# A change to a kernel

A Trainium2 kernel in raw Bass. Each change is traced through the code before it is run; then its result is given, and at the end why.

## The inputs

From the reference program:

~~~python
D_MODEL = 1024
BATCH = 1
SEQ = 256
DEPTH = 1
D_MIX = D_MODEL
D_CONF = D_MIX // 4
D_ATT = D_MIX // 4
D_SC = D_MIX // 4
D_POOL = D_MIX - D_CONF - D_ATT - D_SC
HEAD_DIM = 64
N_ATT_HEADS = D_ATT // HEAD_DIM
CONF_KERNEL = 31
SC_KERNEL = 3
POOL_WINDOWS = (2, 4, 8, 16)
N_POOL_GROUPS = len(POOL_WINDOWS)
POOL_GROUP_DIM = D_POOL // N_POOL_GROUPS
D_FF = 4 * D_MODEL
D_PLE = 256
Q_BLOCK = 128
EPS = 1e-6
SPLITS = (2 * D_CONF, D_ATT, D_ATT, D_ATT, N_ATT_HEADS, D_SC, D_SC, D_SC, D_POOL)
D_IN = sum(SPLITS)
SPLIT_IDX = tuple(int(s) for s in np.cumsum(SPLITS)[:-1])
DEPTH_2 = 2
N_EVEN = (DEPTH_2 + 1) // 2
N_ODD = DEPTH_2 // 2
ROPE_THETA = 10000.0
MLA_HEADS = 8
MLA_Q_LORA = 384
MLA_KV_LORA = 256
MLA_NOPE = 64
MLA_ROPE = 32
MLA_V = 64
DIFF_HEADS = 4
DIFF_HD = 64
DIFF_V = 2 * DIFF_HD
A_IN = MLA_Q_LORA + MLA_KV_LORA + MLA_ROPE + 2 * DIFF_HEADS * 2 * DIFF_HD + DIFF_HEADS * DIFF_V
A_MIX = MLA_HEADS * MLA_V + DIFF_HEADS * DIFF_V
SSM_HEADS = 8
def setup_inputs(seed=0):
    out = dict(first_inputs(seed))
    for name, value in second_inputs(seed + 1).items():
        if name != "x":
            out[name + "_2"] = value
    return out
def setup_inputs(seed=0):
    import zlib
    import numpy as np
    out = dict(_drawn_inputs(seed))
    spreads = {}
    factors = {'b_forget': 8.0,
     'conf_ln_g': 2.872,
     'conf_ln_b': 7.677,
     'pool_scale': 2.773,
     'g_ple_pre': 5.235,
     'a_q_norm_2': 8.0,
     'a_kv_norm_2': 8.0,
     'a_lq1_2': 5.757,
     'a_lk1_2': 200.0,
     'a_subln_2': 9.11,
     's_conv_b_2': 6.762,
     's_d_2': 200.0,
     's_norm_2': 39.65,
     'h_g_norm_2': 72.714,
     'h_lower_bound_2': 8.0,
     'norm_ffn_2': 5.936,
     'a_lq2_2': 5.433,
     'a_lk2_2': 4.901,
     's_dt_bias_2': 8.0,
     's_a_log_2': 8.0}
    for name, (base, spread) in spreads.items():
        noise = np.random.default_rng([zlib.crc32(name.encode()), seed]).standard_normal(out[name].shape)
        drawn = base * np.exp(spread * noise) if base else spread * noise
        out[name] = jnp.asarray(drawn.astype(out[name].dtype))
    for name, factor in factors.items():
        out[name] = (out[name] * factor).astype(out[name].dtype)
    return out
~~~

## The kernel

This version passes the check below. Parts that the changes do not touch are left out, as marked.

~~~python
from contextlib import ExitStack
import numpy as np
import concourse.bass as bass
from concourse import mybir
ALU = mybir.AluOpType
ACT = mybir.ActivationFunctionType
F32 = mybir.dt.float32
F32R = mybir.dt.float32r
BF16 = mybir.dt.bfloat16
I32 = mybir.dt.int32
AX = mybir.AxisListType.X
EPS = 1e-6
LAMBDA0 = 0.8 - 0.6 * float(np.exp(-0.3 * 0))
NEG = -1e30
NRAW = 3
# ... lines 16 to 58 left out
    def up(self, name, *step):
        s, by = STEPS_OF.get(name, name), 16 if name.startswith("dma") else 1
        n = self.now.get(s, 0) + by
        self.now[s] = n
        assert self.value.setdefault((name, step), n) == n, (name, step)
        return self.semaphore(s), by
    def at(self, name, *step):
        return self.semaphore(STEPS_OF.get(name, name)), self.value[name, step] if self.filled else 1
# ... lines 67 to 74 left out
HALF = (slice(0, 512), slice(512, 1024))
def tokens(tb):
    return slice(128 * tb, 128 * tb + 128)
def program(nc, D, out):
    with ExitStack() as ctx:
# ... lines 80 to 87 left out
        up, at = tally.up, tally.at
        ps = [ctx.enter_context(nc.psum_tensor(f"ps{i}", [128, 512], F32)) for i in range(8)]
        cst = sb("cst", [128, C_N])
        prm = sb("prm", [128, P_N])
        rows = sb("rows", [128, 2, 1024])
# ... lines 93 to 97 left out
        hs = sb("hs", [128, 2, 1024])
# ... lines 99 to 104 left out
        fh = sb("fh", [128, 3, 512], F32R)
        fl = sb("fl", [128, 3, 512], F32R)
# ... lines 107 to 111 left out
        st = sb("st", [128, 96])
# ... lines 113 to 217 left out
        S = {}
# ... lines 219 to 229 left out
        UP, DOWN = {}, {}
# ... lines 231 to 253 left out
        def raw_of(i):
            return raw[i % NRAW][:, 0:slots[i][1] * slots[i][2]]
        def high_of(i):
            return wh[i % NW][:, 0:slots[i][1] * slots[i][2]]
# ... lines 258 to 262 left out
        ACC = {1: ((6, 0), (7, 2)), 2: ((6, 0), (3, 1)), 3: ((7, 2), (3, 1)), 4: ((4, 2), (7, 3)), 5: ((7, 1), (0, 2)),
# ... lines 264 to 266 left out
        LAST = {1: S["out"][0], 2: DOWN["ff"][15], 3: S["gate"][3], 4: S["aout"][1], 5: DOWN["f0"][10], 6: S["sout"][3],
                7: DOWN["f1"][10]}
        def sums_ready(n, tb, half):
            return at("pe_slot", LAST[n]) if (tb, half) == (1, 1) else at("pe_sums", n, tb, half)
# ... lines 271 to 289 left out
        def tensor(e):
            def mm(o, a, b, start, stop):
                return e.matmul(o, a, b, start=start, stop=stop, skip_group_check=True)
            def mm3(o, a, al, b, bl, start, stop):
                mm(o, a, b, start, False)
                mm(o, al, b, False, False)
                return mm(o, a, bl, False, stop)
            def turn(o, x):
                return e.transpose(o, x, C(C_ID))
            def weight(i):
                return [y.rearrange("p (k n) -> p k n", k=slots[i][1]) for y in (high_of(i), low_of(i))]
            def feat(i, o):
                wH, wL = weight(i)
                kt, nt = slots[i][1], slots[i][2] // 128
# ... lines 304 to 314 left out
            def feat_parts(i, banks):
                wH, wL = weight(i)
                kt = slots[i][1]
# ... lines 318 to 327 left out
            def tok(i, outs, tb, k0=0, first=True, final=True, x=(xh, xl), x_low=None):
                wH, wL = weight(i)
                kt, s = slots[i][1], tokens(tb)
# ... lines 331 to 359 left out
            def project_half(n, sl, i, tb, half, x_low=None):
                s, c, o = tokens(tb), HALF[half], ps[ACC[n][tb][half]][:, :]
                wH, wL = weight(sl[i])
# ... lines 363 to 375 left out
            def project_end(n, sl, tb, half, order, x_low=None):
                s, c, o = tokens(tb), HALF[half], ps[ACC[n][tb][half]][:, :]
                for i in order[2:]:
                    wH, wL = weight(sl[i])
# ... lines 380 to 406 left out
            def first_mixer():
# ... lines 408 to 418 left out
                wH, wL = weight(S["a"])
# ... lines 420 to 543 left out
            def ffn(l):
                ups, down, n, gated = UP[l], DOWN[l], len(DOWN[l]), l != "ff"
# ... lines 546 to 560 left out
                def down_end(tb, half):
                    for j in range(n - 3, n):
                        wH, wL = weight(down[j])
                        if (tb, half) == (0, 0):
                            e.wait_ge(*halves_ready(down[j]))
                            e.wait_ge(*at("dve_hidden_low", l, j))
                        for k in range(2):
                            c = slice(256 * k + 128 * tb, 256 * k + 128 * tb + 128)
                            d = mm3(ps[ACC[s_next][tb][half]][:, :], fh[:, j % 3, c], fl[:, j % 3, c], wH[:, k, HALF[half]],
                                    wL[:, k, HALF[half]], False, j == n - 1 and k == 1)
                        if (tb, half) == (1, 1):
                            d.then_inc(*up("pe_slot", down[j]))
                    if (tb, half) != (1, 1):
                        d.then_inc(*up("pe_sums", s_next, tb, half))
                def down_end_blocks():
                    for j in range(n - 3, n):
                        wH, wL = weight(down[j])
                        if gated and j == n - 2:
                            norm_turn(s_next, 0)
                        for half in range(2):
                            for k in range(2):
                                c = slice(256 * k + 128, 256 * k + 256)
                                d = mm3(ps[ACC[s_next][1][half]][:, :], fh[:, j % 3, c], fl[:, j % 3, c], wH[:, k, HALF[half]],
                                        wL[:, k, HALF[half]], False, j == n - 1 and k == 1)
                            if (j, half) == (n - 1, 0):
                                d.then_inc(*up("pe_sums", s_next, 1, 0))
                        d.then_inc(*up("pe_slot", down[j]))
# ... lines 588 to 642 left out
                            e.wait_ge(*at("dve_head_low", l, 1, 4 if j - 3 < 3 else 6))
                        down_block(j - 3, 0)
                        down_block(j - 3, 1)
                for half in range(2):
                    down_end(0, half)
# ... lines 648 to 655 stand in the diff
                d = tok(S["proj"], [(ps[bank[0][c]][:, :], HALF[c]) for c in range(2)], 0, x=phl)
                d.then_inc(*up("pe_proj"))
                norm_turn(2, 0)
                tok(S["proj"], [(ps[bank[1][c]][:, :], HALF[c]) for c in range(2)], 1, x=phl)
                e.wait_ge(*at("act_xh", 2, 0, 1))
# ... lines 661 to 673 left out
            def wide(n, names, banks):
                todo = [(name, i) for name in names for i in range(2)]
                e.wait_ge(*at("act_xh", n, 0, 1))
                for tb in range(2):
                    for name, i in todo:
                        if (tb, name, i) == (0, *todo[-1]):
                            norm_turn(n, 1)
                        d = tok(S[name][i], [(ps[banks[name][tb]][:, :], slice(0, 512))], tb, 4 * i, i == 0, i == 1,
# ... lines 682 to 686 left out
            def attention():
# ... lines 688 to 690 left out
                for i in range(4):
                    for tb in range(2):
                        tok(S["lat"][i], [(ps[lb[tb][c]][:, 0:336], slice(336 * c, 336 * c + 336)) for c in range(2)], tb, 2 * i,
# ... lines 694 to 805 left out
                wH, wL = weight(S["ukv"])
# ... lines 807 to 817 left out
                d.then_inc(*up("pe_slot", S["ukv"]))
# ... lines 819 to 1011 left out
        def scalar(e):
            squares = []
            def square(step, src, acc, scale):
                i, n = len(squares) % 2, src.shape[1]
                if len(squares) >= 2:
                    e.wait_ge(*at("act_square", *squares[-2]))
                squares.append(step)
                e.activation(junk[:, 512 * i:512 * i + n], src, ACT.Square, scale=scale, accum_out=acc).then_inc(
                    *up("act_square", *step))
            high = [0]
            def highs(upto):
                while high[0] <= min(upto, len(slots) - 1):
                    i = high[0]
                    e.wait_ge(*at(f"dma_raw{i % NRAW}", i))
                    if i >= NW:
                        e.wait_ge(*at("pe_slot", i - NW))
                    e.activation(high_of(i), raw_of(i), ACT.Copy).then_inc(*up("act_high", i))
                    high[0] += 1
            def norm_high(n, tb):
                for c in range(2):
                    e.wait_ge(*at("dve_xf", n, tb, c))
                    e.activation(xh[:, 4 * c:4 * c + 4, tokens(tb)], xf[:, 4 * c:4 * c + 4, tokens(tb)], ACT.Copy).then_inc(
                        *up("act_xh", n, tb, c))
            def part_high(t0, t1, tb, step):
                e.activation(xh[:, t0:t1, tokens(tb)], xf[:, t0:t1, tokens(tb)], ACT.Copy).then_inc(*up("act_part_high", *step))
            def norm_squares(n, tb):
                for c in range(2):
                    if n == 0:
                        e.wait_ge(*at(f"dma_h{tb}"))
                    else:
                        e.wait_ge(*at("dve_h", n, tb, c))
                    square(("norm", n, tb, c), h[:, tb, HALF[c]], st[:, 3 * tb + c:3 * tb + c + 1], 1.0 / 32)
            def post_squares(n, tb):
                for c in range(2):
                    if n < 3:
                        e.wait_ge(*sums_ready(n, tb, c))
                        src = ps[ACC[n][tb][c]][:, :]
                    else:
                        e.wait_ge(*at("dve_embed", tb, c))
                        src = e0[:, tb, HALF[c]]
                    square(("post", n, tb, c), src, st[:, 6 + 3 * tb + c:7 + 3 * tb + c], 1.0 / 32)
            def softplus(who, x, a, u, w, l, between=None):
# ... lines 1054 to 1057 left out
                if between:
                    between()
                e.wait_ge(*at("dve_softplus", who, "1+u"))
                e.wait_ge(*at("act_square", *squares[-1]))
# ... lines 1062 to 1066 left out
                if k == 0:
                    e.wait_ge(*at("dve_glu", 1))
                if k >= 7:
                    e.wait_ge(*at("pool_tap", k - 6))
                e.activation(cacc[:, 1, :] if k == 0 else tap_ring[:, k % 6, :], upad[:, 1, k:k + 256], ACT.Identity,
                             scale=P("dw", TAPS + k)).then_inc(*up("act_tap", k))
# ... lines 1073 to 1087 stand in the diff
                e.wait_ge(*at("dma_cst"))
                for i, (o, c) in enumerate(((idb, C_ID), (mab, C_MA), (mtb, C_MT))):
                    e.activation(o[:, :], C(c), ACT.Copy).then_inc(*up("act_masks", i))
                e.wait_ge(*at("pe_slot", S["b"]))
                e.activation(sg, ps[5][:, :], ACT.Sigmoid).then_inc(*up("act_sigmoid"))
                highs(5)
# ... lines 1094 to 1097 left out
                R = slice(0, 36)
# ... lines 1099 to 1103 left out
                e.wait_ge(*at("pe_slot", S["q"]))
                for i in range(2):
                    r = slice(64 * i, 64 * i + 64)
                    e.activation(qm.rearrange("p (t i) n -> p t i n", i=2)[r, :, i, :],
                                 ps[7][r, :].rearrange("p (t n) -> p t n", t=2), ACT.Copy, scale=0.125).then_inc(*up("act_q", i))
                taps(10, 12)
                e.wait_ge(*at("pe_slot", S["k"]))
                e.activation(kT, ps[0][:, :].rearrange("p (t n) -> p t n", t=2), ACT.Copy).then_inc(*up("act_k"))
                highs(7)
                e.wait_ge(*at("pe_slot", S["v"]))
                e.activation(vs, ps[1][:, :].rearrange("p (t n) -> p t n", t=2), ACT.Copy).then_inc(*up("act_v"))
                taps(12, 14)
                e.wait_ge(*at("pe_slot", S["p"]))
                e.activation(pv, ps[2][:, :].rearrange("p (t n) -> p t n", t=2), ACT.Copy).then_inc(*up("act_pool_v"))
                highs(8)
                taps(14, 17)
                e.wait_ge(*at("pe_slot", S["h"]))
                e.activation(hsb, ps[3][:, :], ACT.Copy).then_inc(*up("act_short_h"))
                highs(9)
                taps(17, 19)
                for t in range(2):
                    e.wait_ge(*at("pe_band", t))
                    for i in range(2):
                        r = slice(64 * i, 64 * i + 64)
                        e.activation(dT[r, t, :], ps[(5, 4)[t]][r, 256 * i:256 * i + 256], ACT.Copy).then_inc(
                            *up("act_pool_diff", 2 * t + i))
                def forget_exp(i):
                    c, o = 64 + 6 * i, ps[(6, 7, 1, 5)[i]]
                    e.wait_ge(*at("dve_forget_max", i, 1))
                    for q, (lo, hi) in enumerate(((0, 128), (128, 384))):
                        e.activation(Pf[:, i, lo:hi], o[:, lo:hi], ACT.Exp, bias=st[:, c + q:c + q + 1],
                                     accum_out=st[:, c + 2 + q:c + 3 + q]).then_inc(*up("act_forget_exp", i, q))
                def forget_turned(i):
# ... lines 1137 to 1139 left out
                    e.activation(PTf[:, i % 3, :], ps[(4, 5, 5, 4)[i]][:, 0:384], ACT.Copy).then_inc(*up("act_forget_turned", i))
                def forget_out(i):
                    r = slice(64 * (i % 2), 64 * (i % 2) + 64)
                    e.wait_ge(*at("pe_forget_mixed", i))
                    e.activation(xf[r, 2 + i // 2, :], ps[(1, 3, 5, 1)[i]][r, 0:256], ACT.Copy).then_inc(
                        *up("act_forget_out", i))
                def forget_probs(i):
                    c = 64 + 6 * i
                    e.wait_ge(*at("dve_forget_inverse", i))
                    for q, (lo, hi) in enumerate(((0, 128), (128, 384))):
# ... lines 1150 to 1171 left out
                e.wait_ge(*at("pe_slot", S["sb"]))
# ... lines 1173 to 1198 left out
                e.activation(xf[:, 0:2, :], ps[3][:, :].rearrange("p (t n) -> p t n", t=2), ACT.Copy).then_inc(
# ... lines 1200 to 1212 left out
            def ffn(l):
                ups, down, n, gated = UP[l], DOWN[l], len(DOWN[l]), l != "ff"
                head, s = HEADS[l], NORM[l]
                def head_block(tb):
                    e.wait_ge(*(at("pe_slot", ups[head - 1][-1]) if tb else at("pe_head", l)))
# ... lines 1218 to 1220 left out
                def head_turned(tb, t0, m, b):
                    e.wait_ge(*at("pe_head_turned", l, tb, t0))
                    e.activation(f6[:, t0 % 6:t0 % 6 + m, tokens(tb)], ps[b][:, 0:128 * m].rearrange("p (k n) -> p k n", k=m),
                                 ACT.Copy).then_inc(*up("act_head_high", l, tb, t0))
# ... lines 1225 to 1238 left out
                else:
# ... lines 1240 to 1242 left out
                    e.wait_ge(*at("pe_slot", down[0]))
                    head_turned(0, 6, 2, 4)
                    head_turned(1, 6, 2, 5)
                for j in range(head, n):
# ... lines 1247 to 1254 left out
                    if j >= 3:
                        e.wait_ge(*at("pe_slot", down[j - 3]))
                    e.activation(fh[:, j % 3, :], fb[:, j % 2, :], ACT.Copy).then_inc(*up("act_hidden_high", l, j))
                    if l == "ff" and j == n - 4:
                        e.wait_ge(*at("dma_pT"))
                        e.activation(phl[0][:, :, :], pT, ACT.Copy).then_inc(*up("act_p_high"))
                highs(down[n - 1] + 1)
            def gate():
                def embed(tb):
                    e.wait_ge(*(at("pe_slot", S["proj"]) if tb else at("pe_proj")))
                    for c in range(2):
                        e.activation(e0[:, tb, HALF[c]], ps[((4, 5), (6, 0))[tb][c]][:, :], ACT.Copy).then_inc(
                            *up("act_embed", tb, c))
                def sigmoids(tb):
                    for c in range(2):
                        e.wait_ge(*sums_ready(3, tb, c))
                        e.activation(sgm[:, tb, HALF[c]], ps[ACC[3][tb][c]][:, :], ACT.Sigmoid).then_inc(*up("act_gate", tb, c))
# ... lines 1272 to 1292 left out
            def attention():
# ... lines 1294 to 1358 left out
                e.wait_ge(*at("pe_slot", S["dv"][1]))
                for tb in range(2):
                    e.activation(dvs[:, tb, :], ps[(3, 1)[tb]][:, :], ACT.Copy).then_inc(*up("act_dv", tb))
# ... lines 1362 to 1366 left out
                for i in range(2):
                    e.wait_ge(*at("pe_slot", S["uq"][i]))
                    e.wait_ge(*at("pe_latent_turned", 1, 1))
                    e.wait_ge(*at("dve_rope_read", "k", 1))
                    for tb in range(2):
                        v = ps[((7, 5), (6, 3))[tb][i]][:, 0:384].rearrange("p (a b) -> p a b", a=4)
                        o = qf[:, tb, 384 * i:384 * i + 384].rearrange("p (a b) -> p a b", a=4)
                        e.activation(o[:, :, 0:64], v[:, :, 0:64], ACT.Copy).then_inc(*up("act_q_latent", i, tb))
# ... lines 1375 to 1377 left out
                e.wait_ge(*at("pe_slot", S["ukv"]))
                for tb in range(2):
                    kv = kf[:, tb, :].rearrange("p (a b) -> p a b", a=8)
                    e.activation(kv[:, :, 0:64], ps[(7, 6)[tb]][:, :].rearrange("p (a b) -> p a b", a=8), ACT.Copy).then_inc(
                        *up("act_k_latent", tb))
                    e.activation(vm[:, tb, :], ps[(4, 5)[tb]][:, :], ACT.Copy).then_inc(*up("act_v_latent", tb))
                tick(6, do)
                for c in range(2):
                    for j, o in enumerate((qT, kT2)):
                        for tb in range(2):
                            e.wait_ge(*at("pe_qk_turned", j, tb, c))
                            e.activation(o[0:96, 4 * c:4 * c + 4, tokens(tb)],
                                         ps[((0, 7), (4, 6))[tb][j]][0:96, :].rearrange("p (k n) -> p k n", k=4),
                                         ACT.Copy).then_inc(*up("act_qk_turned", j, tb, c))
# ... lines 1392 to 1423 left out
            def between():
                norm_squares(5, 0)
                highs(S["z"][1])
                norm_high(5, 0)
                highs(S["hi"][0])
                norm_squares(5, 1)
                highs(S["hi"][1])
            def recurrent():
# ... lines 1432 to 1435 left out
                def z_silu(tb):
                    e.wait_ge(*(at("pe_slot", S["z"][1]) if tb else at("pe_wide", "z")))
                    e.activation(sz[:, tb, :], ps[(3, 4)[tb]][:, :], ACT.Silu).then_inc(*up("act_z", tb))
                def hi_copy(tb):
                    e.wait_ge(*(at("pe_slot", S["hi"][1]) if tb else at("pe_wide", "hi")))
                    e.activation(hiv[:, tb, :], ps[(7, 1)[tb]][:, :], ACT.Copy).then_inc(*up("act_hi", tb))
# ... lines 1442 to 1451 left out
                for i in range(2):
                    v = ps[3 + i][:, :].rearrange("p (t n) -> p t n", t=2)
                    e.wait_ge(*at("pe_slot", S["hf"][i]))
# ... lines 1455 to 1463 left out
                for i in range(4):
                    e.wait_ge(*at("pe_slot", S["xbc"][i]))
                    e.activation(xf[:, 2 * i:2 * i + 2, :], ps[XBC_BANK[i]][:, :].rearrange("p (t n) -> p t n", t=2),
                                 ACT.Copy).then_inc(*up("act_xbc", i))
# ... lines 1468 to 1471 left out
                def queries(i):
                    e.wait_ge(*at("pe_slot", S["hq"][i]))
# ... lines 1474 to 1494 left out
                e.activation(ST2, ps[7][:, :].rearrange("p (h n) -> p h n", h=4), ACT.Copy).then_inc(*up("act_between"))
# ... lines 1496 to 1504 left out
                def state_squares(tb):
                    e.wait_ge(*at("dve_state_gated", tb))
                    for g in range(2):
                        square(("state", tb, g), xs[:, tb, 256 * g:256 * g + 256], st[:, 2 * tb + g:2 * tb + g + 1], 1.0)
# ... lines 1509 to 1511 left out
                for tb in range(2):
                    e.wait_ge(*(at("pe_slot", S["hg"][1]) if tb else at("pe_hg")))
# ... lines 1514 to 1528 left out
                norm_squares(6, 0)
# ... lines 1530 to 1532 left out
                norm_squares(6, 1)
                highs(UP["f1"][1][1])
            first_mixer()
            ffn("ff")
            gate()
            attention()
            ffn("f0")
# ... lines 1540 to 1551 stand in the diff
                while low[0] <= min(upto, len(slots) - 1):
                    i = low[0]
                    e.wait_ge(*at("act_high", i))
                    e.tensor_tensor(low_of(i), raw_of(i), high_of(i).bitcast(F32), ALU.subtract).then_inc(*up("dve_lo", i))
                    low[0] += 1
            def low_half(i, half):
                n = slots[i][1] * slots[i][2] // 2
                c = slice(n * half, n * half + n)
                assert i == low[0]
                if half == 0:
                    e.wait_ge(*at("act_high", i))
                d = e.tensor_tensor(low_of(i)[:, c], raw_of(i)[:, c], high_of(i)[:, c].bitcast(F32), ALU.subtract)
# ... lines 1564 to 1566 left out
            def low_part(t0, t1, tb):
                s = tokens(tb)
                return e.tensor_tensor(xl[:, t0:t1, s], xf[:, t0:t1, s], xh[:, t0:t1, s].bitcast(F32), ALU.subtract)
            def gained(t0, m, tb, bank, gain):
                return e.tensor_tensor(xf[:, t0:t0 + m, tokens(tb)], ps[bank][:, 0:128 * m].rearrange("p (k n) -> p k n", k=m),
                                       gain.unsqueeze(2).to_broadcast([128, m, 128]), ALU.mult)
            def norm_mean(n, tb):
# ... lines 1574 to 1582 stand in the diff
                norm_mean(n, tb)
                norm_scale(n, tb)
            def norm_columns(n, tb):
                for c in range(2):
                    e.wait_ge(*at("pe_turned", n, tb, c))
                    gained(4 * c, 4, tb, TURN[n][tb][c], GAIN[n][:, 4 * c:4 * c + 4]).then_inc(*up("dve_xf", n, tb, c))
# ... lines 1589 to 1595 left out
            def post_rows(n, tb, between=None):
                if n == 3:
                    for c in range(2):
                        e.wait_ge(*at("act_gate", tb, c))
                        e.tensor_tensor(e0[:, tb, HALF[c]], e0[:, tb, HALF[c]], sgm[:, tb, HALF[c]], ALU.mult).then_inc(
                            *up("dve_embed", tb, c))
                if between:
                    between()
                r = st[:, 8 + 3 * tb:9 + 3 * tb]
                e.wait_ge(*at("act_square", "post", n, tb, 1))
                e.tensor_scalar(r, st[:, 6 + 3 * tb:7 + 3 * tb], st[:, 7 + 3 * tb:8 + 3 * tb], EPS, ALU.add, ALU.add).then_inc(
                    *up("dve_mean", "post", n, tb))
                if tb == 0:
                    e.wait_ge(*at(*ROW_READY[n]))
                for c in range(2):
                    x = e0[:, tb, HALF[c]] if n == 3 else ps[ACC[n][tb][c]][:, :]
                    e.tensor_tensor(hs[:, tb, HALF[c]], x, ROW[n][:, HALF[c]], ALU.mult).then_inc(*up("dve_post", n, tb, c))
                e.wait_ge(*at("pool_rstd", "post", n, tb))
                for c in range(2):
                    e.wait_ge(*at("dve_post", n, tb, c))
                    e.scalar_tensor_tensor(h[:, tb, HALF[c]], hs[:, tb, HALF[c]], r, h[:, tb, HALF[c]], ALU.mult,
                                           ALU.add).then_inc(*up("dve_h", n, tb, c))
            def residual(n, tb):
                for c in range(2):
                    e.wait_ge(*sums_ready(n, tb, c))
                    e.tensor_tensor(h[:, tb, HALF[c]], h[:, tb, HALF[c]], ps[ACC[n][tb][c]][:, :], ALU.add).then_inc(
                        *up("dve_h", n, tb, c))
            def softplus(who, x, a, u, w, l, between=None):
                e.wait_ge(*at("act_softplus", who, "exp"))
                e.tensor_scalar(w, u, 1.0, None, ALU.add).then_inc(*up("dve_softplus", who, "1+u"))
                e.wait_ge(*at("dve_softplus", who, "1+u"))
                e.tensor_scalar(a, w, -1.0, None, ALU.add).then_inc(*up("dve_softplus", who, "kept"))
                e.wait_ge(*at("dve_softplus", who, "kept"))
                e.tensor_tensor(a, u, a, ALU.subtract).then_inc(*up("dve_softplus", who, "lost"))
                if between:
                    between()
# ... lines 1632 to 1635 left out
                e.tensor_tensor(a, a, l, ALU.add).then_inc(*up("dve_softplus", who, "mended"))
                e.wait_ge(*at("dve_softplus", who, "mended"))
                e.scalar_tensor_tensor(x, x, 0.0, a, ALU.max, ALU.add).then_inc(*up("dve_softplus", who, "y"))
            QB = ((0, 128), (128, 384))
            def first_mixer():
                def taps(a, b):
                    o = cacc[:, 0, :]
                    for k in range(a, b):
                        x, w = upad[:, 0, k:k + 256], P("dw", k)
                        if k == 0:
                            e.wait_ge(*at("dve_glu", 0))
                            e.tensor_scalar(o, x, w, None, ALU.mult).then_inc(*up("dve_tap", k))
# ... lines 1648 to 1655 stand in the diff
                    norm_columns_low(0, tb)
                for t in range(2):
                    x, y, z = (z.rearrange("p (k n) -> p k n", k=8)[:, :, 128 * t:128 * t + 128]
                               for z in (raw_of(0), high_of(0), low_of(0)))
                    e.wait_ge(*(at("act_high", 0) if t else at("act_first_high")))
                    e.tensor_tensor(z, x, y.bitcast(F32), ALU.subtract).then_inc(*(up("dve_lo", 0) if t else up("dve_first_low")))
# ... lines 1662 to 1670 left out
                R, F4, G4 = slice(0, 36), slice(0, 4), slice(32, 36)
                fx, fa, fu, fw = (ft[R, i, :] for i in range(4))
                e.wait_ge(*at("pe_forget"))
                e.tensor_scalar(fx, ps[6][R, 0:256], P("bf")[R], -1.0, ALU.add, ALU.mult).then_inc(
# ... lines 1675 to 1685 left out
                e.tensor_tensor_scan(fa, fu, fx, 0.0, ALU.mult, ALU.add).then_inc(*up("dve_forget_sum"))
# ... lines 1687 to 1698 left out
                def forget_max(i):
                    e.wait_ge(*at("pe_forget_logits", i))
                    for q, (lo, hi) in enumerate(QB):
# ... lines 1702 to 1725 left out
                e.wait_ge(*at("pe_slot", S["c"]))
# ... lines 1727 to 1735 left out
                for t in range(2):
                    for k in (1, 2):
                        e.wait_ge(*(at("act_short_tap", t) if k == 1 else at("dve_short_tap", t, k - 1)))
                        e.scalar_tensor_tensor(scv[:, t, :], cpad[:, t, k:k + 256], P("sc", 3 * t + k), scv[:, t, :], ALU.mult,
                                               ALU.add).then_inc(*up("dve_short_tap", t, k))
                e.wait_ge(*at("pe_slot", S["sb"]))
# ... lines 1742 to 1771 left out
            def ffn(l):
                ups, down, n, gated = UP[l], DOWN[l], len(DOWN[l]), l != "ff"
# ... lines 1774 to 1792 left out
                def add_parts(j, which, x, banks):
                    e.wait_ge(*at("pe_slot", ups[j][which]))
                    for t in range(2):
                        e.tensor_reduce(x[:, j % 2, 256 * t:256 * t + 256], ps[banks[t]][:, :].rearrange("p (a b) -> p b a", a=2),
                                        AX, ALU.add).then_inc(*up("dve_sum", l, j, which, t))
# ... lines 1798 to 2037 left out
            def between():
                e.tensor_tensor(st[:, 12:16], P("lb1", 0, 4), P("lb0", 0, 4), ALU.subtract).then_inc(*up("dve_bound"))
                residual(5, 0)
                norm_rows(5, 0)
                norm_columns(5, 0)
                norm_columns_low(5, 0)
                lows(S["z"][1])
                residual(5, 1)
                lows(S["hi"][0])
                norm_mean(5, 1)
                lows(S["hi"][1])
                norm_scale(5, 1)
            def recurrent():
# ... lines 2051 to 2069 left out
                for i in range(2):
                    for t in (2 * i, 2 * i + 1):
                        e.wait_ge(*at("act_forget", i))
                        e.tensor_scalar(G[:, t, :], G[:, t, :], st[:, 16 + t:17 + t], st[:, 8 + t:9 + t], ALU.mult,
                                        ALU.add).then_inc(*up("dve_forget_gate", t))
# ... lines 2075 to 2082 left out
                def conv(i):
                    e.wait_ge(*at("act_xbc", i))
                    for t in (2 * i, 2 * i + 1):
                        e.tensor_scalar(xb[:, t, :], xf[:, t, :], P("cw", 4 * t + 3), None, ALU.mult).then_inc(
                            *up("dve_conv_tap", t, 3))
                        for k in (2, 1):
                            e.wait_ge(*at("dve_conv_tap", t, k + 1))
                            e.scalar_tensor_tensor(xb[:, t, 3 - k:256], xf[:, t, 0:253 + k], P("cw", 4 * t + k),
                                                   xb[:, t, 3 - k:256], ALU.mult, ALU.add).then_inc(*up("dve_conv_tap", t, k))
                        e.wait_ge(*at("dve_conv_tap", t, 1))
                        e.scalar_tensor_tensor(xb[:, t, 3:256], xf[:, t, 0:253], P("cw", 4 * t), xb[:, t, 3:256], ALU.mult,
                                               ALU.add).then_inc(*up("dve_conv", t))
                e.wait_ge(*at("act_log_forget"))
                e.wait_ge(*at("dve_ones"))
                for t in range(4):
                    e.tensor_tensor_scan(G[:, t, :], ones, lg[:, t, :], 0.0, ALU.mult, ALU.add).then_inc(*up("dve_decay_sum", t))
# ... lines 2099 to 2149 left out
                def state_gated(tb):
# ... lines 2151 to 2156 left out
                    e.tensor_tensor(y, y, ps[(7, 1)[tb]][:, :], ALU.add).then_inc(*up("dve_state_sum", tb))
# ... lines 2158 to 2160 left out
                def state_mean(tb):
                    e.wait_ge(*at("act_square", "state", tb, 1))
                    e.tensor_scalar(st[:, 4 + 2 * tb:6 + 2 * tb], st[:, 2 * tb:2 * tb + 2], 1.0 / 256, EPS, ALU.mult,
                                    ALU.add).then_inc(*up("dve_mean", "state", tb))
# ... lines 2165 to 2175 left out
                def gated_mean(tb):
                    e.wait_ge(*at("act_gated_square", tb))
                    e.tensor_reduce(st[:, 20 + 4 * tb:24 + 4 * tb], ov[:, tb, :].rearrange("p (a b) -> p a b", a=4), AX,
                                    ALU.add).then_inc(*up("dve_gated_sum", tb))
                    e.wait_ge(*at("dve_gated_sum", tb))
                    e.tensor_scalar(st[:, 28 + 4 * tb:32 + 4 * tb], st[:, 20 + 4 * tb:24 + 4 * tb], 1.0 / 128, EPS, ALU.mult,
                                    ALU.add).then_inc(*up("dve_mean", "gated", tb))
# ... lines 2183 to 2242 left out
                residual(6, 0)
                norm_rows(6, 0)
                norm_low(6, 0)
                residual(6, 1)
                lows(UP["f1"][0][1])
                norm_mean(6, 1)
                lows(UP["f1"][1][0])
                norm_scale(6, 1)
                lows(UP["f1"][1][1])
            first_mixer()
            ffn("ff")
            gate()
            attention()
            ffn("f0")
# ... lines 2257 to 2275 stand in the diff
                e.tensor_tensor(x, x, P("mhalf", 0, x.shape[1]), ALU.pow).then_inc(*up("pool_rstd", *step))
            def norm_rstd(n, tb):
                rstd(st[:, 3 * tb + 2:3 * tb + 3], "norm", n, tb)
            def post_rstd(n, tb):
                rstd(st[:, 8 + 3 * tb:9 + 3 * tb], "post", n, tb)
            for i, x in enumerate((wf, wpb, upad, qm, cpad, NCt, CQ)):
# ... lines 2282 to 2290 left out
            e.wait_ge(*at("act_high", 3))
            e.dma_start(band, D["band"]).then_inc(*up("dma_band"))
            e.dma_start(wpw, D["w_conf_pw"].rearrange("(k p) n -> p k n", p=128)).then_inc(*up("dma_pw"))
            for g in range(4):
                r = slice(64 * (g % 2), 64 * (g % 2) + 64)
                e.dma_start(wpb[r, g // 2, r], D["w_pool"][g]).then_inc(*up("dma_wp", g))
            e.dma_start(rows[:, 0, :], D["g_mix_post"].partition_broadcast(128)).then_inc(*up("dma_row0", 0))
            e.dma_start(rows[:, 1, :], D["g_mlp_post"].partition_broadcast(128)).then_inc(*up("dma_row1", 0))
            e.dma_start(srow[:, :], D["srow"].partition_broadcast(128)).then_inc(*up("dma_srow"))
            for k in range(1, TAPS):
# ... lines 2301 to 2303 left out
                e.tensor_tensor(cacc[:, 1, :], cacc[:, 1, :], tap_ring[:, k % 6, :], ALU.add).then_inc(*up("pool_tap", k))
# ... lines 2305 to 2308 left out
            e.dma_start(rows[:, 0, :], D["g_ple_post"].partition_broadcast(128)).then_inc(*up("dma_row0", 1))
# ... lines 2310 to 2316 left out
            e.dma_start(rows[:, 1, :], D["norm_final_2"].partition_broadcast(128)).then_inc(*up("dma_row1", 1))
# ... lines 2318 to 2356 left out
                    norm_rstd(n, tb)
        def sync(e):
            for tb in range(2):
                e.dma_start(h[:, tb, :], D["x"][tokens(tb), :]).then_inc(*up(f"dma_h{tb}"))
            e.dma_start(prm[:, :], D["prm"]).then_inc(*up("dma_prm"))
            e.dma_start(cst[:, 0:128], D["cst"][:, 0:128]).then_inc(*up("dma_ident"))
# ... lines 2363 to 2374 stand in the diff
        block = ctx.enter_context(nc.Block())
        @block.sync
        def _(e):
            sync(e)
        @block.tensor
        def _(e):
# ... lines 2381 to 2390 left out
def constants():
# ... lines 2392 to 2401 left out
    for dim, at in ((32, 0), (64, 32)):
        inv = (f(1) / np.power(f(10000.0), np.arange(0, dim, 2, dtype=f) / f(dim))).astype(f)
        ang = (pos[:, None] * inv[None, :]).astype(f)
        for tb in range(2):
# ... lines 2406 to 2411 left out
    for g, w in enumerate((2, 4, 8, 16)):
# ... lines 2413 to 2416 left out
    for n, m in enumerate(LEVELS):
# ... lines 2418 to 2421 left out
def kernel(**inputs):
# ... lines 2423 to 2431 left out
    for name, src in (("g_mix_pre", a["g_mix_pre"][0]), ("g_mlp_pre", a["g_mlp_pre"][0]), ("g_ple_pre", a["g_ple_pre"][0]),
# ... lines 2433 to 2437 left out
        put(name, tiles(src))
    for name, src in (("dw", a["w_conf_dw"][0]), ("sc", a["w_sc"][0]), ("cw", a["s_conv_w_2"][0])):
# ... lines 2440 to 2469 left out
~~~

## The check

Each version is built for the chip and then run in the instruction-level simulator with its race detector on. The run must end, and the outputs must be finite and agree with the reference within bounds. A version can fail by a data race, a semaphore race, a deadlock, NaN or inf, wrong values, a read of memory that it has not written, or a refusal by the build. The simulator fills memory that was never written with NaN and refuses most reads of bytes that still belong to an earlier tile.

## Change 1, to the kernel above

~~~diff
--- before.py
+++ after.py
@@ -648,8 +648,17 @@
                 if l != "f1":
                     down_end_blocks()
                 else:
-                    for half in range(2):
-                        down_end(1, half)
+                    down_end(1, 0)
+                    for j in range(n - 3, n):
+                        wH, wL = weight(down[j])
+                        for q in ((slice(0, 512),) if j < n - 1 else (slice(0, 256), slice(256, 512))):
+                            for k in range(2):
+                                c, w = slice(256 * k + 128, 256 * k + 256), slice(512 + q.start, 512 + q.stop)
+                                d = mm3(ps[ACC[7][1][1]][:, q], fh[:, j % 3, c], fl[:, j % 3, c], wH[:, k, w], wL[:, k, w],
+                                        False, j == n - 1 and k == 1)
+                            if j == n - 1 and q.start == 0:
+                                d.then_inc(*up("pe_third"))
+                        d.then_inc(*up("pe_slot", down[j]))
             def gate():
                 bank, order = ((4, 5), (6, 0)), (0, 1, 2, 3)
                 e.wait_ge(*at("dve_p_low"))
@@ -1073,15 +1082,17 @@
             def first_mixer():
                 norm_squares(0, 0)
                 norm_squares(0, 1)
+                def first_high(t):
+                    x, y = (z.rearrange("p (k n) -> p k n", k=8)[:, :, 128 * t:128 * t + 128] for z in (raw_of(0), high_of(0)))
+                    e.wait_ge(*(at("dma_raw0", 0) if t else at("dma_first")))
+                    e.activation(y, x, ACT.Copy).then_inc(*(up("act_high", 0) if t else up("act_first_high")))
+                first_high(0)
                 e.wait_ge(*at("pool_rstd", "norm", 0, 1))
                 for c in range(2):
                     e.activation(hs[:, 1, HALF[c]], h[:, 1, HALF[c]], ACT.Identity, scale=st[:, 5:6]).then_inc(*up("act_hs", c))
                 norm_high(0, 0)
                 norm_high(0, 1)
-                e.wait_ge(*at("dma_raw0", 0))
-                for t in range(2):
-                    x, y = (z.rearrange("p (k n) -> p k n", k=8)[:, :, 128 * t:128 * t + 128] for z in (raw_of(0), high_of(0)))
-                    e.activation(y, x, ACT.Copy).then_inc(*(up("act_high", 0) if t else up("act_first_high")))
+                first_high(1)
                 high[0] = 1
                 highs(4)
                 e.wait_ge(*at("dma_ident"))
@@ -1540,12 +1551,20 @@
             between()
             recurrent()
             ffn("f1")
+            norm_squares(7, 0)
             for tb in range(2):
-                norm_squares(7, tb)
+                if tb == 1:
+                    for i, (c, acc) in enumerate(((slice(0, 512), 3), (slice(512, 768), 4), (slice(768, 1024), 0))):
+                        e.wait_ge(*(at("dve_h", 7, 1, 0) if i == 0 else at("dve_last_h", i)))
+                        if i == 2:
+                            e.wait_ge(*at("dve_mean", "norm", 7, 0))
+                        square(("last", i), h[:, 1, c], st[:, acc:acc + 1], 1.0 / 32)
                 e.wait_ge(*at("pool_rstd", "norm", 7, tb))
-                e.wait_ge(*at("dve_final", tb, 1))
+                e.wait_ge(*(at("dve_final", 1, 2) if tb else at("dve_final", 0, 1)))
                 e.activation(hs[:, tb, HALF[1]], hs[:, tb, HALF[1]], ACT.Identity, scale=st[:, 3 * tb + 2:3 * tb + 3]).then_inc(
                     *up("act_out", tb))
+            e.wait_ge(*at("act_out", 1))
+            e.dma_start(out[tokens(1), HALF[1]], hs[:, 1, HALF[1]]).then_inc(*up("dma_last"))
         def vector(e):
             low = [0]
             def lows(upto):
@@ -1574,9 +1593,11 @@
                 e.wait_ge(*at("act_square", "norm", n, tb, 1))
                 e.tensor_scalar(st[:, 3 * tb + 2:3 * tb + 3], st[:, 3 * tb:3 * tb + 1], st[:, 3 * tb + 1:3 * tb + 2], EPS,
                                 ALU.add, ALU.add).then_inc(*up("dve_mean", "norm", n, tb))
-            def norm_scale(n, tb):
+            def norm_scale(n, tb, between=None):
                 e.wait_ge(*at("pool_rstd", "norm", n, tb))
                 for c in range(2):
+                    if c == 1 and between:
+                        between()
                     e.tensor_scalar(hs[:, tb, HALF[c]], h[:, tb, HALF[c]], st[:, 3 * tb + 2:3 * tb + 3], None,
                                     ALU.mult).then_inc(*up("dve_hs", n, tb, c))
             def norm_rows(n, tb):
@@ -1648,8 +1669,8 @@
                         else:
                             e.wait_ge(*at("dve_tap", k - 1))
                             e.scalar_tensor_tensor(o, x, w, o, ALU.mult, ALU.add).then_inc(*up("dve_tap", k))
-                norm_rows(0, 0)
-                norm_mean(0, 1)
+                norm_mean(0, 0)
+                norm_scale(0, 0, lambda: norm_mean(0, 1))
                 for tb in range(2):
                     norm_columns(0, tb)
                 for tb in range(2):
@@ -2257,19 +2278,36 @@
             between()
             recurrent()
             ffn("f1")
-            for tb in range(2):
-                residual(7, tb)
-                e.wait_ge(*at("act_square", "norm", 7, tb, 1))
-                r = st[:, 3 * tb + 2:3 * tb + 3]
-                e.tensor_scalar(r, st[:, 3 * tb:3 * tb + 1], st[:, 3 * tb + 1:3 * tb + 2], EPS, ALU.add, ALU.add).then_inc(
-                    *up("dve_mean", "norm", 7, tb))
-                e.wait_ge(*at("dma_row1", 1))
-                for c in (1, 0):
-                    e.tensor_tensor(hs[:, tb, HALF[c]], h[:, tb, HALF[c]], rows[:, 1, HALF[c]], ALU.mult).then_inc(
-                        *up("dve_final", tb, c))
+            def final(tb, i, c):
+                e.tensor_tensor(hs[:, tb, c], h[:, tb, c], rows[:, 1, c], ALU.mult).then_inc(*up("dve_final", tb, i))
+            def final_scale(tb):
                 e.wait_ge(*at("pool_rstd", "norm", 7, tb))
                 e.wait_ge(*at("dve_final", tb, 0))
-                e.tensor_scalar(hs[:, tb, HALF[0]], hs[:, tb, HALF[0]], r, None, ALU.mult).then_inc(*up("dve_out", tb))
+                e.tensor_scalar(hs[:, tb, HALF[0]], hs[:, tb, HALF[0]], st[:, 3 * tb + 2:3 * tb + 3], None, ALU.mult).then_inc(
+                    *up("dve_out", tb))
+            residual(7, 0)
+            norm_mean(7, 0)
+            e.wait_ge(*at("dma_row1", 1))
+            for c in (1, 0):
+                final(0, c, HALF[c])
+            final_scale(0)
+            e.wait_ge(*sums_ready(7, 1, 0))
+            e.tensor_tensor(h[:, 1, HALF[0]], h[:, 1, HALF[0]], ps[ACC[7][1][0]][:, :], ALU.add).then_inc(*up("dve_h", 7, 1, 0))
+            e.wait_ge(*at("dve_h", 7, 1, 0))
+            final(1, 0, HALF[0])
+            for i in (1, 2):
+                c, o = slice(256 + 256 * i, 512 + 256 * i), ps[ACC[7][1][1]][:, 256 * i - 256:256 * i]
+                e.wait_ge(*(at("pe_third") if i == 1 else at("pe_slot", LAST[7])))
+                if i == 2:
+                    e.wait_ge(*at("act_square", "last", 1))
+                    e.tensor_tensor(st[:, 5:6], st[:, 3:4], st[:, 4:5], ALU.add).then_inc(*up("dve_last_sum"))
+                e.tensor_tensor(h[:, 1, c], h[:, 1, c], o, ALU.add).then_inc(*up("dve_last_h", i))
+                e.wait_ge(*at("dve_last_h", i))
+                final(1, i, c)
+            e.wait_ge(*at("dve_last_sum"))
+            e.wait_ge(*at("act_square", "last", 2))
+            e.tensor_scalar(st[:, 5:6], st[:, 5:6], st[:, 0:1], EPS, ALU.add, ALU.add).then_inc(*up("dve_mean", "norm", 7, 1))
+            final_scale(1)
         def gpsimd(e):
             def rstd(x, *step):
                 e.wait_ge(*at("dve_mean", *step))
@@ -2363,12 +2401,20 @@
             for i, (src, kt, n) in enumerate(slots):
                 if i >= NRAW:
                     e.wait_ge(*halves_ready(i - NRAW))
-                e.dma_start(raw_of(i).rearrange("p (k n) -> p k n", k=kt), src).then_inc(*up(f"dma_raw{i % NRAW}", i))
+                raw_i = raw_of(i).rearrange("p (k n) -> p k n", k=kt)
+                if i == 0:
+                    e.dma_start(raw_i[:, :, 0:128], src[:, :, 0:128]).then_inc(*up("dma_first"))
+                    e.dma_start(raw_i[:, :, 128:256], src[:, :, 128:256]).then_inc(*up("dma_raw0", 0))
+                else:
+                    e.dma_start(raw_i, src).then_inc(*up(f"dma_raw{i % NRAW}", i))
             for tb in range(2):
                 for c in range(2):
+                    if (tb, c) == (1, 1):
+                        continue
                     e.wait_ge(*(at("act_out", tb) if c else at("dve_out", tb)))
                     e.dma_start(out[tokens(tb), HALF[c]], hs[:, tb, HALF[c]]).then_inc(*up("dma_out", tb, c))
-            e.wait_ge(*at("dma_out", 1, 1))
+            e.wait_ge(*at("dma_out", 1, 0))
+            e.wait_ge(*at("dma_last"))
         for walk in (sync, tensor, scalar, vector, gpsimd):
             walk(Idle())
         tally.fill()
~~~

### Trace

1. The diff in order:
 - PE tail of `ffn("f1")`: `down_end(1, 1)` becomes an inline loop; the last j is split into column ranges 0:256 and 256:512 of bank `ACC[7][1][1]`. It adds semaphore `pe_third` and keeps `pe_slot`.
 - ACT `first_mixer`: `first_high(t)` handles halves of slot 0; half 0 waits on the new `dma_first`.
 - ACT ending: `norm_squares(7, 1)` becomes three "last" squares into `st` columns 3, 4, 0; ACT issues the final output DMA on `dma_last`.
 - DVE `norm_scale`: an optional `between` call.
 - DVE `first_mixer`: `norm_mean(0, 1)` moves between the two halves of `norm_scale(0, 0)`.
 - DVE ending: token block 1 is done in pieces 0:512, 512:768, 768:1024, with `dve_last_h` and `dve_last_sum`.
 - SP: slot 0 is loaded in two DMAs; the store of (1,1) leaves SP, which now waits on `dma_last`.

2. Slot 0 load. `raw_i[:, :, 0:128]` increments `dma_first` by 16, and `raw_i[:, :, 128:256]` increments `dma_raw0` by 16. The existing view, with k=8 and halves at `128 * t`, fixes the width at 256, so the two DMAs cover the slot. Can a half be read before it lands? `first_high(0)` waits on `dma_first` and `first_high(1)` on `dma_raw0`, step 0. DVE's low halves wait on `act_first_high` and `act_high`, each incremented after the matching ACT copy. The two DMAs use separate semaphores, so neither can fill the other's count of 16. `high[0] = 1` still skips slot 0 in `highs`. This closes.

3. Start order. ACT now waits on `dma_first` before it waits on `pool_rstd` for (0,1). Could that cycle? SP issues `h`, `prm`, the identity and then slot 0, and the first `NRAW` slots wait on nothing in the printed loop. DVE does `norm_mean(0, 0)`, waits on `pool_rstd` (0,0), scales c=0, does `norm_mean(0, 1)`, then scales c=1. The mean of (0,1) needs only `act_square` (0,1,1), whose instruction stands before `first_high(0)` on ACT. Increments of `dve_mean` stay in the order (0,0), (0,1). No cycle follows from these lines.

4. PE arithmetic. `LAST[7]` is `DOWN["f1"][10]`, so n=11 and j runs 8, 9, 10. For j=8 and j=9, q is 0:512, and w is 512:1024, which is `HALF[1]`. For j=10, q=0:256 takes w=512:768 and q=256:512 takes w=768:1024. Each range gets k=0 and k=1, three matmuls per k. All have `start=False`, so no `first_mm` clears the partial sums. The value is the same sum, column by column. `pe_slot` is incremented once for each down slot, and `down_end(1, 0)` still increments `pe_sums` for (7,1,0). Values and counts close.

5. Order on the split bank. In the last j, PE does the six matmuls of columns 0:256, with `pe_third` on the sixth, then goes straight on to six matmuls into columns 256:512 of the same `ps[ACC[7][1][1]]`. Each `ps` tensor is `[128, 512]` fp32, 2 KiB per partition, which is one bank. On DVE:
 `e.wait_ge(*(at("pe_third") if i == 1 else at("pe_slot", LAST[7])))`
 followed by `e.tensor_tensor(h[:, 1, c], h[:, 1, c], o, ALU.add)`, where for i=1 o is columns 0:256 of that bank. May DVE read while PE writes? The bytes are disjoint, so byte for byte there is no overlap. The Trainium skill's PSUM page, however, measures a TensorE write with a VectorE read in one bank and one 32-partition quadrant as `PSUM_COLLISION`, disjoint columns included, and says colliding reads mostly return wrong data. Both accesses use all 128 partitions, hence all four quadrants.

6. Does anything order that pair? PE has no wait between the `pe_third` increment and the next matmul. DVE's read at i=1 waits on `pe_third`, not on `pe_slot`. Its earlier work (`final(1, 0, ...)` after `pe_sums` of (7,1,0)) could run late enough to miss the window, but no semaphore enforces that: 24 matmuls per half give DVE time to be already waiting at `pe_third`. The i=2 read waits on `pe_slot` and is safe. The i=1 read is released precisely as the six matmuls begin, so the conflict is unordered.

7. Was this already the style of the passing code? The replaced `residual(7, 1)` used `sums_ready`, which for (1,1) is `pe_slot` of the last slot, so DVE came to the bank after PE's last write. The (1,0) half lives in another `ACC` entry. The printed `forget_exp` waits on `dve_forget_max` for q=1 before either of its reads of the bank. Which bank `ACC[7][1][1]` is stands in a line left out, but the finding needs only that both sides name the same one.

8. ACT squares. ("last",0) waits on `dve_h` (7,1,0) and writes `st` column 3; ("last",1) waits on `dve_last_h` 1 and writes column 4; ("last",2) waits on `dve_last_h` 2 and on `dve_mean` (7,0), then writes column 0. Does column 0 lose the older sum? `norm_mean(7, 0)` has read it by then. DVE waits for ("last",1) before adding columns 3 and 4; the third square cannot supply that count, because it needs `dve_last_h` 2, issued after that wait. Sources span 512, 256 and 256 columns, so `junk` stays within its halves. This closes.

9. Mean and scaling. `dve_last_sum` writes column 5 and is waited on; with ("last",2) done, the mean adds column 0 and `EPS`. Pool's `norm_rstd(7, 1)` uses column 5 after `dve_mean`. Each scale of 1/32 squared gives the mean over 1024, so the norm is unchanged. `final(1, 1)` and `final(1, 2)` cover `HALF[1]`; ACT waits on `dve_final` (1,2). For block 0, c runs (1, 0), and ACT's wait on (0,1) is met by the first increment.

10. Ending. ACT waits on `act_out` 1 before its own DMA of `hs[:, 1, HALF[1]]`. SP skips (1,1) and waits on `dma_out` (1,0) and on `dma_last`. No output quarter is lost and no wait lacks its increment. Whether the five new semaphores fit cannot be totalled from the printed lines.

11. Weighing. Loads, waits, counts and arithmetic close. The one fault found is the early read of columns 0:256 after `pe_third` while PE writes columns 256:512 of the same bank, with nothing ordering the two. The forecast is that the race check reports a PSUM bank conflict; the remaining doubt is whether disjoint columns of a bank are treated as a conflict there.

Verdict before the run: it fails with a data race (chance of passing: 29 in 100).

### Result

The version failed with a data race.

~~~text
PsumBankConflict: PSUM bank conflict (core 0): DVE READ(ps2) and the earlier PE WRITE(ps2) both use PSUM bank 2, partitions 0-31, and nothing orders them: the earlier instruction is PE instruction #5305 and engine DVE is only synchronized with PE instructions through #5299.
Prior Instruction I-6346 :  PE Matmult out=[dt.float32@ps2_set+256:[[512, 128], [1, 256]]] in=[dt.float32r@wl2_set+1792:[[2048, 128], [1, 256]], dt.float32r@fh_set+896:[[1536, 128], [1, 128]]] start_tensor_calc=False stop_tensor_calc=True tile_size=(128, 128) tile_position=(0, 0)  update:S[pe_slot]++1
Current Instruction I-9487 : DVE TensorTensor wait:S[pe_third]>=1 out=[dt.float32@h_set+1536:[[2048, 128], [1, 256]]] in=[dt.float32@h_set+1536:[[2048, 128], [1, 256]], dt.float32@ps2_set:[[512, 128], [1, 256]]] op=AluOpType.add  update:S[dve_last_h]++1
~~~

## Trying a fix

Steps 5 and 6 found this fault: DVE I-9487, released by `pe_third`, reads `ps2` columns 0:256 while PE I-6346, at offset 256 under `pe_slot`, may write. Making PE wait for `dve_last_h` 1 between ranges orders both and keeps the early read.

~~~diff
--- before.py
+++ after.py
@@ -653,4 +653,6 @@
                         wH, wL = weight(down[j])
                         for q in ((slice(0, 512),) if j < n - 1 else (slice(0, 256), slice(256, 512))):
+                            if q.start == 256:
+                                e.wait_ge(*at("dve_last_h", 1))
                             for k in range(2):
                                 c, w = slice(256 * k + 128, 256 * k + 256), slice(512 + q.start, 512 + q.stop)
~~~

The six matmuls into columns 256:512 now follow the DVE read at i=1, and the i=2 read still follows `pe_slot`. The new wait could close a cycle, but DVE reaches i=1 needing only `pe_third` and earlier sums. The second `dve_last_h` increment comes after `pe_slot`, hence after PE's wait. The remaining risk is a later fault that the first one hid, in the ending; passing is likely. Chance of passing: 87 in 100.

The patched version passed the check.

The run confirms the patched version under the check; it was not run on a chip. The patch cures the fault, and the split into two column ranges stays. It gives up the overlap of PE's last six matmuls with DVE's add of columns 0:256. "needing only `pe_third` and earlier sums" is false: DVE also waits there on `dma_row1`, on ACT's squares and on Pool's `pool_rstd` for block 0, none of which waits for those six matmuls.

## Why change 1 failed

The rule that decides the case is that PE and DVE must be ordered by bank and quadrant, not by bytes. The check enforces it, and the Trainium skill's PSUM page states it. Before the change, the wait on `pe_slot` of `LAST[7]` put the whole read of this sum after PE's last write.

A chip would be harmed whenever the accesses overlap in time: the page reports error 1004 and mostly wrong data from colliding reads.

The trace in hindsight. The forecast was right, and by the right cause. Steps 5 and 6 decided it. The gap from #5299 to #5305 in the message is the six matmuls that follow `pe_third`.

Step 6 is false in "24 matmuls per half": three values of j, two of k and three matmuls per `mm3` give 18 for `down_end(1, 0)`, while the split half issues 6 + 6 + 12 = 24.

Step 10's five are the new names `dma_first`, `pe_third`, `dve_last_h`, `dve_last_sum` and `dma_last`; the patched version adds none, and its pass shows that they fit. The bank number in step 7 stood on a left-out line, and the message gives ps2. The result settles the doubt in step 11: disjoint columns of a bank do count as a conflict.

To carry over. When a change signals a consumer before the producer's last matmul, check whether the later matmuls still write the bank the consumer reads, with nothing that orders them after that read; disjoint columns in the same bank and quadrant do not separate PE from DVE.
